# Reordering the start-up vector work: the first weight chunk's low-part split against the first token tile's normalisation

A Trainium2 kernel in Tile, reviewed for correctness before it was run.

## The reference

~~~python
import math
import jax, jax.numpy as jnp
from jax import lax
import numpy as np
D_MODEL = 1024
BATCH = 1
SEQ = 1024
DEPTH = 1
DEC_BATCH = 1
DEC_SEQ = 32
PAST_LEN = 128
CHUNK = 64
Q_BLOCK = 128
N_MEM = 256
EPS = 1e-6
DA_HEADS = 4
DA_HEAD_DIM = D_MODEL // 16
DA_VDIM = 2 * DA_HEAD_DIM
DA_QK = DA_HEADS * 2 * DA_HEAD_DIM
DA_WIDTH = DA_HEADS * DA_VDIM
ROPE_THETA = 500000.0
ROT_DIM = DA_HEAD_DIM // 4
LRU_WIDTH = D_MODEL // 4
LRU_BLOCKS = 4
LRU_BLOCK = LRU_WIDTH // LRU_BLOCKS
CONV_W = 4
LRU_C = 8.0
MX_HEADS = 4
MX_HEAD_DIM = D_MODEL // 16
MX_WIDTH = MX_HEADS * MX_HEAD_DIM
MIX_WIDTH = DA_WIDTH + LRU_WIDTH + MX_WIDTH
IN_SIZES = (DA_QK, DA_QK, DA_WIDTH, DA_WIDTH, LRU_WIDTH, LRU_WIDTH, MX_WIDTH, MX_WIDTH)
IN_WIDTH = 2 * DA_QK + 2 * DA_WIDTH + 2 * LRU_WIDTH + 2 * MX_WIDTH
kernel_name = "hybrid_diffattn_rglru_memxattn_stream_step"
def rms_norm(x, g):
    xf = x.astype(jnp.float32)
    y = xf * lax.rsqrt(jnp.mean(xf * xf, axis=-1, keepdims=True) + EPS)
    return (y * g.astype(jnp.float32)).astype(x.dtype)
def rope(x, pos):
    half = ROT_DIM // 2
    inv = ROPE_THETA ** (-jnp.arange(0, ROT_DIM, 2, dtype=jnp.float32) / ROT_DIM)
    ang = pos.astype(jnp.float32)[:, None] * inv[None, :]
    shape = (1, pos.shape[0]) + (1,) * (x.ndim - 3) + (half,)
    cos = jnp.cos(ang).reshape(shape)
    sin = jnp.sin(ang).reshape(shape)
    xr = x[..., :ROT_DIM].astype(jnp.float32)
    x1, x2 = xr[..., :half], xr[..., half:]
    rot = jnp.concatenate([x1 * cos - x2 * sin, x2 * cos + x1 * sin], axis=-1).astype(x.dtype)
    return jnp.concatenate([rot, x[..., ROT_DIM:]], axis=-1)
def split_cols(t, sizes):
    idx, acc = [], 0
    for s in sizes[:-1]:
        acc += s
        idx.append(acc)
    return jnp.split(t, idx, axis=-1)
def diff_attend(q, k, v, q_pos, k_pos, lam):
    s = jnp.einsum('bqhcd,bkhcd->bhcqk', q, k).astype(jnp.float32) * (DA_HEAD_DIM ** -0.5)
    mask = (k_pos[None, :] // CHUNK) <= (q_pos[:, None] // CHUNK)
    s = jnp.where(mask[None, None, None], s, jnp.float32(-1e30))
    p = jax.nn.softmax(s, axis=-1)
    w = p[:, :, 0] - lam * p[:, :, 1]
    return jnp.einsum('bhqk,bkhe->bqhe', w.astype(v.dtype), v)
def lru_branch(xb, conv_buf, h0, conv_w, conv_b, w_a, b_a, w_x, b_x, lru_lambda):
    B, T, W = xb.shape
    xp = jnp.concatenate([conv_buf.astype(xb.dtype), xb], axis=1)
    xc = conv_b
    for j in range(CONV_W):
        xc = xc + xp[:, j:j + T] * conv_w[j]
    new_buf = xp[:, -(CONV_W - 1):]
    xbk = xc.reshape(B, T, LRU_BLOCKS, LRU_BLOCK)
    r = jax.nn.sigmoid(jnp.einsum('btni,nij->btnj', xbk, w_a).reshape(B, T, W) + b_a)
    i = jax.nn.sigmoid(jnp.einsum('btni,nij->btnj', xbk, w_x).reshape(B, T, W) + b_x)
    log_a = -LRU_C * r.astype(jnp.float32) * jax.nn.softplus(-lru_lambda.astype(jnp.float32))
    a = jnp.exp(log_a)
    b = jnp.sqrt(-jnp.expm1(2.0 * log_a)) * (i * xc).astype(jnp.float32)
    def combine(e, l):
        return (e[0] * l[0], l[0] * e[1] + l[1])
    a_cum, h = lax.associative_scan(combine, (a, b), axis=1)
    h = h + a_cum * h0.astype(jnp.float32)[:, None, :]
    return h.astype(xb.dtype), new_buf, h[:, -1].astype(xb.dtype)
def mem_kv(mem, mem_norm_g, w_mem_kv, mx_k_norm_g):
    B, N, _ = mem.shape
    kv = rms_norm(mem, mem_norm_g) @ w_mem_kv
    k, v = split_cols(kv, (MX_WIDTH, MX_WIDTH))
    k = rms_norm(k.reshape(B, N, MX_HEADS, MX_HEAD_DIM), mx_k_norm_g)
    return k, v.reshape(B, N, MX_HEADS, MX_HEAD_DIM)
def layer(x, q_pos, past_k, past_v, conv_buf, h0, m_k, m_v, p, lambda_init, blocked):
    B, T, _ = x.shape
    hn = rms_norm(x, p['norm_g'])
    proj = hn @ p['w_in']
    dq, dk, dv, dg, lx, lg, mq, mg = split_cols(proj, IN_SIZES)
    q = rope(rms_norm(dq.reshape(B, T, DA_HEADS, 2, DA_HEAD_DIM), p['da_q_norm_g']), q_pos)
    k_new = rope(rms_norm(dk.reshape(B, T, DA_HEADS, 2, DA_HEAD_DIM), p['da_k_norm_g']), q_pos)
    v_new = dv.reshape(B, T, DA_HEADS, DA_VDIM)
    if past_k is None:
        k_all, v_all, k_pos = k_new, v_new, q_pos
    else:
        k_all = jnp.concatenate([past_k.astype(k_new.dtype), k_new], axis=1)
        v_all = jnp.concatenate([past_v.astype(v_new.dtype), v_new], axis=1)
        k_pos = jnp.arange(past_k.shape[1] + T, dtype=jnp.int32)
    f32 = jnp.float32
    lam = (jnp.exp(jnp.sum(p['lambda_q1'].astype(f32) * p['lambda_k1'].astype(f32)))
           - jnp.exp(jnp.sum(p['lambda_q2'].astype(f32) * p['lambda_k2'].astype(f32))) + lambda_init)
    if blocked:
        nb = T // Q_BLOCK
        qb = q.reshape(B, nb, Q_BLOCK, DA_HEADS, 2, DA_HEAD_DIM).transpose(1, 0, 2, 3, 4, 5)
        pb = q_pos.reshape(nb, Q_BLOCK)
        ob = lax.map(lambda a: diff_attend(a[0], k_all, v_all, a[1], k_pos, lam), (qb, pb))
        o = ob.transpose(1, 0, 2, 3, 4).reshape(B, T, DA_HEADS, DA_VDIM)
    else:
        o = diff_attend(q, k_all, v_all, q_pos, k_pos, lam)
    o = rms_norm(o, p['da_subln_g']) * (1.0 - lambda_init)
    out_a = o.reshape(B, T, DA_WIDTH) * jax.nn.silu(dg)
    hl, new_buf, h_last = lru_branch(lx, conv_buf, h0, p['lru_conv_w'], p['lru_conv_b'], p['lru_w_a'],
                                     p['lru_b_a'], p['lru_w_x'], p['lru_b_x'], p['lru_lambda'])
    out_b = hl * jax.nn.silu(lg)
    qm = rms_norm(mq.reshape(B, T, MX_HEADS, MX_HEAD_DIM), p['mx_q_norm_g'])
    sm = jnp.einsum('bqhd,bkhd->bhqk', qm, m_k.astype(qm.dtype)).astype(f32) * (MX_HEAD_DIM ** -0.5)
    pm = jax.nn.softmax(sm, axis=-1)
    om = jnp.einsum('bhqk,bkhd->bqhd', pm.astype(qm.dtype), m_v.astype(qm.dtype)).reshape(B, T, MX_WIDTH)
    out_c = om * jax.nn.silu(mg)
    y = x + jnp.concatenate([out_a, out_b, out_c], axis=-1) @ p['w_out']
    return y, k_new, v_new, new_buf, h_last
def setup_inputs(seed: int = 0) -> dict:
    key = jax.random.key(seed)
    ks = jax.random.split(key, 40)
    n = lambda i, shape, s=1.0: jax.random.normal(ks[i], shape, jnp.float32) * s
    a8 = jax.random.uniform(ks[39], (DEPTH, LRU_WIDTH), jnp.float32, 0.9, 0.999)
    a0 = a8 ** (1.0 / LRU_C)
    return {
        'x_prompt': n(0, (BATCH, SEQ, D_MODEL)),
        'x_sample': n(1, (DEC_BATCH, DEC_SEQ, D_MODEL)),
        'mem_prompt': n(2, (BATCH, N_MEM, D_MODEL)),
        'cache_diff_k': n(3, (DEPTH, DEC_BATCH, PAST_LEN, DA_HEADS, 2, DA_HEAD_DIM)),
        'cache_diff_v': n(4, (DEPTH, DEC_BATCH, PAST_LEN, DA_HEADS, DA_VDIM)),
        'cache_mem_k': n(5, (DEPTH, DEC_BATCH, N_MEM, MX_HEADS, MX_HEAD_DIM)),
        'cache_mem_v': n(6, (DEPTH, DEC_BATCH, N_MEM, MX_HEADS, MX_HEAD_DIM)),
        'state_lru_conv': n(7, (DEPTH, DEC_BATCH, CONV_W - 1, LRU_WIDTH)),
        'state_lru_h': n(8, (DEPTH, DEC_BATCH, LRU_WIDTH)),
        'norm_g': 1.0 + n(9, (DEPTH, D_MODEL), 0.02),
        'w_in': n(10, (DEPTH, D_MODEL, IN_WIDTH), D_MODEL ** -0.5),
        'da_q_norm_g': 1.0 + n(11, (DEPTH, DA_HEAD_DIM), 0.02),
        'da_k_norm_g': 1.0 + n(12, (DEPTH, DA_HEAD_DIM), 0.02),
        'lambda_q1': n(13, (DEPTH, DA_HEAD_DIM), 0.1),
        'lambda_k1': n(14, (DEPTH, DA_HEAD_DIM), 0.1),
        'lambda_q2': n(15, (DEPTH, DA_HEAD_DIM), 0.1),
        'lambda_k2': n(16, (DEPTH, DA_HEAD_DIM), 0.1),
        'da_subln_g': 1.0 + n(17, (DEPTH, DA_VDIM), 0.02),
        'lru_conv_w': n(18, (DEPTH, CONV_W, LRU_WIDTH), CONV_W ** -0.5),
        'lru_conv_b': n(19, (DEPTH, LRU_WIDTH), 0.01),
        'lru_w_a': n(20, (DEPTH, LRU_BLOCKS, LRU_BLOCK, LRU_BLOCK), LRU_BLOCK ** -0.5),
        'lru_b_a': n(21, (DEPTH, LRU_WIDTH), 0.01),
        'lru_w_x': n(22, (DEPTH, LRU_BLOCKS, LRU_BLOCK, LRU_BLOCK), LRU_BLOCK ** -0.5),
        'lru_b_x': n(23, (DEPTH, LRU_WIDTH), 0.01),
        'lru_lambda': jnp.log(a0) - jnp.log1p(-a0),
        'mem_norm_g': 1.0 + n(24, (DEPTH, D_MODEL), 0.02),
        'w_mem_kv': n(25, (DEPTH, D_MODEL, 2 * MX_WIDTH), D_MODEL ** -0.5),
        'mx_q_norm_g': 1.0 + n(26, (DEPTH, MX_HEAD_DIM), 0.02),
        'mx_k_norm_g': 1.0 + n(27, (DEPTH, MX_HEAD_DIM), 0.02),
        'w_out': n(28, (DEPTH, MIX_WIDTH, D_MODEL), MIX_WIDTH ** -0.5),
    }
def reference(x_prompt, x_sample, mem_prompt, cache_diff_k, cache_diff_v, cache_mem_k, cache_mem_v,
              state_lru_conv, state_lru_h, norm_g, w_in, da_q_norm_g, da_k_norm_g, lambda_q1, lambda_k1,
              lambda_q2, lambda_k2, da_subln_g, lru_conv_w, lru_conv_b, lru_w_a, lru_b_a, lru_w_x, lru_b_x,
              lru_lambda, mem_norm_g, w_mem_kv, mx_q_norm_g, mx_k_norm_g, w_out):
    Bp, Tp, _ = x_prompt.shape
    Bs, Ts, _ = x_sample.shape
    pos_p = jnp.arange(Tp, dtype=jnp.int32)
    pos_s = cache_diff_k.shape[2] + jnp.arange(Ts, dtype=jnp.int32)
    yp, ys = x_prompt, x_sample
    kp_l, vp_l, mkp_l, mvp_l, cp_l, hp_l = [], [], [], [], [], []
    ks_l, vs_l, cs_l, hs_l = [], [], [], []
    for l in range(DEPTH):
        p = dict(norm_g=norm_g[l], w_in=w_in[l], da_q_norm_g=da_q_norm_g[l], da_k_norm_g=da_k_norm_g[l],
                 lambda_q1=lambda_q1[l], lambda_k1=lambda_k1[l], lambda_q2=lambda_q2[l], lambda_k2=lambda_k2[l],
                 da_subln_g=da_subln_g[l], lru_conv_w=lru_conv_w[l], lru_conv_b=lru_conv_b[l],
                 lru_w_a=lru_w_a[l], lru_b_a=lru_b_a[l], lru_w_x=lru_w_x[l], lru_b_x=lru_b_x[l],
                 lru_lambda=lru_lambda[l], mx_q_norm_g=mx_q_norm_g[l], w_out=w_out[l])
        lambda_init = 0.8 - 0.6 * math.exp(-0.3 * l)
        mk_p, mv_p = mem_kv(mem_prompt, mem_norm_g[l], w_mem_kv[l], mx_k_norm_g[l])
        zbuf = jnp.zeros((Bp, CONV_W - 1, LRU_WIDTH), yp.dtype)
        zh = jnp.zeros((Bp, LRU_WIDTH), yp.dtype)
        yp, k_p, v_p, c_p, h_p = layer(yp, pos_p, None, None, zbuf, zh, mk_p, mv_p, p, lambda_init,
                                       Tp > Q_BLOCK and Tp % Q_BLOCK == 0)
        ys, k_s, v_s, c_s, h_s = layer(ys, pos_s, cache_diff_k[l], cache_diff_v[l], state_lru_conv[l],
                                       state_lru_h[l], cache_mem_k[l], cache_mem_v[l], p, lambda_init, False)
        kp_l.append(k_p); vp_l.append(v_p); mkp_l.append(mk_p); mvp_l.append(mv_p)
        cp_l.append(c_p); hp_l.append(h_p)
        ks_l.append(k_s); vs_l.append(v_s); cs_l.append(c_s); hs_l.append(h_s)
    return (yp, ys,
            jnp.stack(kp_l), jnp.stack(vp_l), jnp.stack(mkp_l), jnp.stack(mvp_l),
            jnp.stack(cp_l), jnp.stack(hp_l),
            jnp.stack(ks_l), jnp.stack(vs_l), jnp.stack(cs_l), jnp.stack(hs_l))
_first_inputs = setup_inputs
def setup_inputs(seed=0):
    import zlib
    import numpy as np
    out = dict(_first_inputs(seed))
    spreads = {}
    factors = {'norm_g': 2.772,
     'da_q_norm_g': 8.0,
     'da_k_norm_g': 3.118,
     'lambda_q1': 3.257,
     'lambda_k1': 4.928,
     'lambda_q2': 3.209,
     'lambda_k2': 4.438,
     'da_subln_g': 22.693,
     'lru_b_a': 35.099,
     'lru_b_x': 24.344,
     'mem_norm_g': 2.844,
     'mx_q_norm_g': 22.256,
     'mx_k_norm_g': 2.726,
     'lru_conv_b': 2.765}
    for name, (base, spread) in spreads.items():
        noise = np.random.default_rng([zlib.crc32(name.encode()), seed]).standard_normal(out[name].shape)
        drawn = base * np.exp(spread * noise) if base else spread * noise
        out[name] = __import__('jax').numpy.asarray(drawn.astype(out[name].dtype))
    for name, factor in factors.items():
        out[name] = (out[name] * factor).astype(out[name].dtype)
    return out
_narrow_inputs = setup_inputs
def setup_inputs(seed=0):
    out = dict(_narrow_inputs(seed))
    wider = {'da_subln_g': 3.14, 'mem_norm_g': 3.2, 'mx_q_norm_g': 5.19, 'mx_k_norm_g': 3.07}
    for name, times in wider.items():
        mean = out[name].mean()
        out[name] = (mean + times * (out[name] - mean)).astype(out[name].dtype)
    return out
_drawn_inputs = setup_inputs
def setup_inputs(seed=0):
    import zlib
    import numpy as np
    out = dict(_drawn_inputs(seed))
    spreads = {}
    factors = {}
    for name, (base, spread) in spreads.items():
        noise = np.random.default_rng([zlib.crc32(name.encode()), seed]).standard_normal(out[name].shape)
        drawn = base * np.exp(spread * noise) if base else spread * noise
        out[name] = __import__('jax').numpy.asarray(drawn.astype(out[name].dtype))
    for name, factor in factors.items():
        out[name] = (out[name] * factor).astype(out[name].dtype)
    return out
~~~

## The kernel before

This version passed the check below.

Parts that the change does not touch are left out, as marked.

~~~python
from contextlib import ExitStack
import concourse.bass as bass
import concourse.tile as tile
from concourse import mybir
from concourse.masks import make_identity
F32 = mybir.dt.float32
F32R = mybir.dt.float32r
AF = mybir.ActivationFunctionType
ALU = mybir.AluOpType
AX = mybir.AxisListType
PSUM = bass.MemoryType.PSUM
DRAM = bass.MemoryType.DRAM
P = 128
T = 1024
NS = 32
TT = T + NS
D = 1024
KT = D // P
NT = T // P
EPS = 1e-6
LAMBDA_INIT = 0.2
NEG = -1e30
E_CONST = 2.718281828459045
_ROWS = (("norm_g", 8), ("mem_norm_g", 8), ("lru_conv_w", 8), ("lru_conv_b", 2), ("lru_b_a", 2), ("lru_b_x", 2),
         ("lru_lambda", 2), ("state_lru_h", 2), ("state_lru_conv", 6), ("da_subln_g", 1))
NR = sum(c for _, c in _ROWS)
_BCAST = ("da_q_norm_g", "da_k_norm_g", "mx_q_norm_g", "mx_k_norm_g", "lambda_q1", "lambda_k1", "lambda_q2",
          "lambda_k2")
ORDER = "h0 lx lg h1 dg0 mk mq h2 h3 dg1".split()
PR = {"att": 6, "consts": 37, "evac": 11, "fetch": 1, "fetch0": 11, "gate": 53, "kq": 27, "lru": 13, "lrus": 58, "lrux": 48, "memc": 33, "meme": 47, "memo": 19, "memp": 48, "mempt": 55, "mems": 3, "mixT": 53, "mixd": 22, "normT": 16, "normT0": 34, "out": 16, "outin": 34, "silu": 18, "split": 56, "split0": 56}
TUNE = {"LAG": 0, "O": 3, "PENALTY": 1283, "S": 6, "acc": 3, "aging": 12, "lanes": 3, "tr": 4, "wACT": 455, "wDVE": 94, "wPE": 11, "wPOOL": 54, "F": 1.07, "M": 200, "twice": 127, "LAG2": 3, "mg0": 0, "mg1": 0, "mg2": 1, "mg3": 2, "mg4": 3}
LEAST = {"acc": 2, "tr": 1, "S": 2, "O": 1}
PE, ACT, DVE, POOL, SP = "PE", "ACT", "DVE", "POOL", "SP"
GET, WAIT, PRIO = "GET", "WAIT", "PRIO"
# ... lines 35 to 60 left out
class Use:
# ... lines 62 to 65 left out
    def rel(self, d, t):
        self.banks.free.append((d, t))
        self.banks.used[self.name] -= 1
class Ring:
    def __init__(self, size):
        self.size, self.pos, self.live = size, 0, []
    def take(self, n):
# ... lines 73 to 76 left out
        for o, e, d in self.live:
            hit = o < end and pos < e or skipped and o < skipped[1] and skipped[0] < e
            if hit:
                if d.d is None:
                    return None
                if d.d.t > t.t:
                    t = d.d
        self.live = [x for x in self.live if not (x[0] < end and pos < x[1])]
        ev = Event()
        self.live.append((pos, end, ev))
        self.pos = end
        return pos, t, ev
class Sched:
    HOP = {(PE, ACT): 200.0, (PE, DVE): 200.0, (DVE, ACT): 130.0, (DVE, POOL): 160.0, (DVE, PE): 230.0,
           (ACT, DVE): 152.0, (ACT, PE): 242.0, (ACT, POOL): 206.0, (POOL, DVE): 60.0, (POOL, PE): 150.0,
           (POOL, ACT): 110.0, (DVE, DVE): 57.0, (POOL, POOL): 102.0, (ACT, ACT): 150.0}
    WINDOW = {PE: TUNE["wPE"], ACT: TUNE["wACT"], DVE: TUNE["wDVE"], POOL: TUNE["wPOOL"], SP: 0.0}
# ... lines 94 to 99 left out
    def spawn(self, gen, prio):
        p = [prio, self.n, gen, None]
        self.n += 1
        self.procs.append(p)
        self._step(p, None)
    def _step(self, p, value):
        try:
            p[3] = p[2].send(value)
            while p[3][0] is PRIO:
                p[0] = p[3][1]
                p[3] = p[2].send(None)
# ... lines 111 to 113 left out
    def _settle(self):
        moved = True
        while moved:
            moved = False
            for p in sorted(self.procs, key=lambda p: (p[0], p[1])):
                r = p[3]
                if r is None:
                    continue
                if r[0] is WAIT and r[1].d is not None:
                    self._step(p, r[1].d)
                    moved = True
                elif r[0] is GET:
                    if not isinstance(r[1], Slots):
                        got = r[1].take(*r[2:])
                        if got is not None:
                            self._step(p, got)
                            moved = True
                    else:
                        n = r[2] if len(r) > 2 else 1
                        if len(r[1].free) >= n:
                            r[1].free.sort(key=lambda d: d.t)
                            got, r[1].free[:] = r[1].free[n - 1], r[1].free[n:]
                            self._step(p, got)
                            moved = True
    def _start(self, op):
        e = op[0]
        t = self.eng[e]
        for d in op[2]:
            t = max(t, d.t + self.HOP.get((d.e, e), 0.0) + (TUNE["M"] if e is PE and d.e is not PE else 0.0))
        return t
    def _ready(self, op):
        return max([0.0] + [d.t + self.HOP.get((d.e, op[0]), 0.0) for d in op[2]])
    def run(self):
        while self.procs:
            self._settle()
            best = {}
            for p in self.procs:
                if p[3][0] in (GET, WAIT):
                    continue
                t = self._start(p[3])
                best.setdefault(p[3][0], []).append((t, p[0], p[1], p))
            if not best:
                if not self.procs:
                    return
                raise RuntimeError("the processes wait for each other: " + str([p[2].__name__ for p in self.procs]))
            if ACT in best:
                best[ACT] = [(t + (TUNE["PENALTY"] if len(p[3]) > 4 and self.table not in p[3][4] else 0.0), a, b, p)
                             for t, a, b, p in best[ACT]]
            e = min(best, key=lambda e: min(best[e])[0])
            lim = min(best[e])[0] + self.WINDOW[e]
            k = TUNE["aging"]
            t, _, _, p = min((c for c in best[e] if c[0] <= lim),
                             key=lambda c: (c[1] if e is PE or not k else self._ready(c[3][3]) + c[1] * k, c[2]))
            op = p[3]
            cost = op[1] * (1.0 if e is PE else TUNE["F"])
            if len(op) > 4 and self.table not in op[4]:
                self.table = op[4][0]
                cost += 1283.0
# ... lines 172 to 177 left out
def c_act(n, ap=0, acc=False, sb=False):
    return (90.0 if sb else 51.0) + 0.833 * n + 93.0 * ap + (93.0 if acc else 0.0)
def c_dve(n, ap=0, fast=False):
    return 68.0 + (0.52 if fast else 1.042) * n + 60.0 * ap
def c_pool(n):
# ... lines 183 to 187 left out
def emit(tc, A, Y):
    nc = tc.nc
    V_, S_, G_, T_, Q_ = nc.vector, nc.scalar, nc.gpsimd, nc.tensor, nc.sync
    class Pool:
        def __init__(self, name, bufs=1, **kw):
            self.side = kw.get("side")
            self.es = ExitStack()
            self.p = self.es.enter_context(tc.tile_pool(name=name, bufs=bufs, **kw))
        def t(self, shape, name, dt=F32, bufs=None, tag=None):
            kw = {} if bufs is None else {"bufs": bufs}
            return self.p.tile(shape, dt, name=name, tag=tag or name, **kw)
        def close(self):
# ... lines 200 to 214 left out
    LO, HI = slice(0, 64), slice(64, P)
# ... lines 216 to 237 left out
    R = {}
# ... lines 239 to 243 left out
    XH = xT.t([P, KT, TT], "XH", F32R)
    XL = xT.t([P, KT, TT], "XL", F32R)
    XS = xT.t([P, KT, 2 * NS], "XS", F32R)
    wp = Pool("wp", side="left")
    WCOLS = 4480
    WH = wp.t([P, WCOLS], "WH", F32R)
    WL = wp.t([P, WCOLS], "WL", F32R)
# ... lines 251 to 256 left out
    def columns():
        d = yield from dma(rows, A["rows"], kb=22)
        g, (bank,) = yield GET, tr_s
        d = yield PE, c_pe(NR), [d, g], lambda: T_.transpose(bank[:, :NR], rows, ident[:NR, :NR])
        d = yield DVE, c_dve(NR), [d], lambda: V_.tensor_copy(pcol, bank[:, :NR])
        tr_s.rel(d, bank)
        pcol_ev.set(d)
# ... lines 264 to 279 left out
    def small_consts():
        yield WAIT, pcol_ev
        lmb = pcol[:, R["lru_lambda"]:R["lru_lambda"] + 2]
        def ts(out, in0, s1, s2, o0, o1=None):
            kw = {} if o1 is None else {"op1": o1}
            return lambda: G_.tensor_scalar(out=out, in0=in0, scalar1=s1, scalar2=s2, op0=o0, **kw)
        def tt(out, in0, in1, o):
            return lambda: G_.tensor_tensor(out=out, in0=in0, in1=in1, op=o)
        d = yield from dma(bc_in.rearrange("p i d -> p (i d)"), A["bcast"].to_broadcast([P, 512]), kb=256)
        d = yield from dma(rope_t, A["rope"], kb=144)
        for i in (1, 3):
            d = yield POOL, c_pool(64), [d], ts(bc_in[:, i, :], bc_in[:, i, :], 8.0, None, ALU.mult)
        consts_ev.set(d)
        d = yield POOL, c_pool(64), [d], tt(lamp[:, 0, :], bc_in[:, 4, :], bc_in[:, 5, :], ALU.mult)
        d = yield POOL, c_pool(64), [d], tt(lamp[:, 1, :], bc_in[:, 6, :], bc_in[:, 7, :], ALU.mult)
        d = yield DVE, c_dve(128), [d], lambda: V_.tensor_reduce(out=lam2, in_=lamp, axis=AX.X, op=ALU.add)
        d = yield POOL, c_pow(2), [d], tt(lam2, econst.to_broadcast([P, 2]), lam2, ALU.pow)
        d = yield POOL, c_pool(1), [d], tt(neglam, lam2[:, 1:2], lam2[:, 0:1], ALU.subtract)
        d = yield POOL, c_pool(1), [d], ts(neglam, neglam, LAMBDA_INIT, None, ALU.subtract)
        d = yield POOL, c_pool(1), [d], ts(spm, lmb, -1.0, 0.0, ALU.mult, ALU.max)
        d = yield POOL, c_pool(1), [d], ts(spx, lmb, 0.0, None, ALU.max)
        d = yield POOL, c_pool(1), [d], tt(spe, spm, spx, ALU.add)
        d = yield POOL, c_pool(1), [d], ts(spe, spe, -1.0, None, ALU.mult)
        d = yield POOL, c_pow(2), [d], tt(spe, econst.to_broadcast([P, 2]), spe, ALU.pow)
        d = yield POOL, c_pool(1), [d], ts(sps, spe, 2.0, None, ALU.add)
        d = yield DVE, 75.0, [d], lambda: V_.reciprocal(out=sps, in_=sps)
        d = yield POOL, c_pool(1), [d], tt(sps, sps, spe, ALU.mult)
        d = yield POOL, c_pool(1), [d], tt(spx, sps, sps, ALU.mult)
        d = yield POOL, c_pool(1), [d], ts(sp4, spx, 1.0 / 17, 1.0 / 15, ALU.mult, ALU.add)
        for m in (13, 11, 9, 7, 5, 3, 1):
            d = yield POOL, c_pool(1), [d], tt(sp4, sp4, spx, ALU.mult)
            d = yield POOL, c_pool(1), [d], ts(sp4, sp4, 1.0 / m, None, ALU.add)
        d = yield POOL, c_pool(1), [d], tt(sp4, sp4, sps, ALU.mult)
        d = yield POOL, c_pool(1), [d], ts(sp4, sp4, 2.0, None, ALU.mult)
        d = yield POOL, c_pool(1), [d], tt(sp4, sp4, spm, ALU.add)
        d = yield POOL, c_pool(1), [d], ts(sp4, sp4, 4.0, None, ALU.mult)
        d = yield POOL, c_pool(1), [d], ts(sm8, sp4, -2.0, None, ALU.mult)
        d = yield POOL, c_pool(1), [d], ts(gs, pc("da_subln_g"), (1.0 - LAMBDA_INIT) * P ** 0.5, None, ALU.mult)
        yield POOL, c_pool(1), [d], lambda: G_.memset(half, 0.5)
    ev = Pool("ev", side="left")
    xst = Pool("xst", side="left")
    rows = xst.t([NR, P], "rows")
    sq = ev.t([P, 4, 65], "sq")
    if tc:
        G_.memset(sq[:, :, 64:], 64 * EPS)
    nat_s, sq_s, slo_s, on_s = Slots(4), Slots(1), Slots(1), Slots(5)
    behind = {1: [], 2: []}
    def split(h, l, src, n, deps, eng_l=DVE, then=()):
        def high():
            S_.activation(out=h, in_=src, func=AF.Copy)
            while then:
                then.pop()()
        d = yield ACT, c_act(n), deps, high
        e, c = (V_, c_dve(n)) if eng_l == DVE else (G_, c_pool(n))
        d2 = yield eng_l, c, [d], lambda: e.tensor_tensor(out=l, in0=src, in1=h.bitcast(F32), op=ALU.subtract)
        return d2
    def split_v(vn, h, l, n, deps):
        d = yield DVE, c_dve(n, fast=True), deps, lambda: V_.tensor_copy(h, vn)
        d = yield POOL, c_pool(n), [d], lambda: G_.tensor_tensor(out=l, in0=vn, in1=h.bitcast(F32), op=ALU.subtract)
        return d
    def rsqrt(rs, ss, n, k, deps):
        d = yield POOL, c_pow(k), deps, lambda: G_.tensor_tensor(
            out=rs[:n], in0=ss[:n], in1=mhalf[:n].to_broadcast([n, k]), op=ALU.pow)
        return d
    def rsqrt_mean(rs, ss, n, k, cnt, deps):
        d = yield POOL, c_pool(k), deps, lambda: G_.tensor_scalar(
            out=rs[:n], in0=ss[:n], scalar1=1.0 / cnt, scalar2=EPS, op0=ALU.mult, op1=ALU.add)
        d = yield from rsqrt(rs, rs, n, k, [d])
        return d
    def gain_qk(n):
        return bc_in[:n, 0:2, :].rearrange("p a (o d) -> p a o d", o=1).to_broadcast([n, 2, 2, 64])
    rs_s = {}
    def head_norm(src, n, c, gain, dst, deps, sb=False, free=None, between=None):
        w = c * 64
        s3 = src.rearrange("p (c d) -> p c d", c=c)
        d3 = dst.rearrange("p (c d) -> p c d", c=c)
        slot = rs_s.setdefault(c, Slots(2))
        g0 = yield GET, sq_s
        d = yield ACT, c_act(w, sb=sb), deps + [g0], lambda: S_.activation(out=sq[:n, :c, :64], in_=s3, func=AF.Square)
        db = (yield between) if between else None
        g1 = yield GET, slot
        ss = ev.t([P, c], f"ss{c}", bufs=2)
        rs = ev.t([P, c], f"rs{c}", bufs=2)
        d = yield DVE, c_dve(w), [d, g1], lambda: V_.tensor_reduce(out=ss[:n], in_=sq[:n, :c], axis=AX.X, op=ALU.add)
        sq_s.rel(d)
        d = yield from rsqrt(rs, ss, n, c, [d])
        ds = yield DVE, c_dve(w), [d], lambda: V_.tensor_tensor(
            out=d3, in0=s3, in1=bcast(rs[:n], [n, c, 64], 2), op=ALU.mult)
        slot.rel(ds)
        if free:
# ... lines 370 to 375 left out
    def rope(dst, i, n, c, deps):
# ... lines 377 to 381 left out
        d = yield POOL, c_pool(32 * c), deps + [g], lambda: G_.tensor_tensor(out=t[:n], in0=x, in1=cs, op=ALU.mult)
        for o, a, b, op in ((0, 0, 8, ALU.subtract), (8, 8, 0, ALU.add)):
            d = yield POOL, c_pool(8 * c), [d], lambda: G_.tensor_tensor(
                out=d3[:, :, o:o + 8], in0=t[:n, :, 0, a:a + 8], in1=t[:n, :, 1, b:b + 8], op=op)
        rt_s.rel(d)
        return d
    def stacks(k, q, deps):
# ... lines 389 to 401 left out
        for o, x, y, w in lo:
            d = yield DVE, c_dve(w) + 80.0, [h], lambda: V_.tensor_tensor(out=o, in0=x, in1=y.bitcast(F32), op=ALU.subtract)
            if twice:
                to, ti = twice.pop(0)
                w = q[5]
                pool = sc.eng[POOL] + c_pool(w) < sc.eng[ACT] + c_act(w, sb=True) + TUNE["twice"]
                if pool:
                    e = yield POOL, 0.75 * c_pool(w), [h], lambda: G_.tensor_copy(to, ti)
                else:
                    e = yield ACT, c_act(w, sb=True) + 50.0, [h], lambda: S_.activation(out=to, in_=ti, func=AF.Copy)
                ready.append(e)
        return d, ready + [d]
    class Chunk:
        def __init__(self, n, srcs, scale):
            self.n, self.srcs, self.scale = n, srcs, scale
            self.ready = [Event() for _ in range(KT)]
            self.off = [None] * KT
            self.gone = [Event() for _ in range(KT)]
            self.got = [Event() for _ in range(KT)]
            self.raw = [None] * KT
            self.buf, self.ring = [WH, WL], w_ring
            self.ks = list(range(KT))
        def h(self, k, c0, n):
            return self.buf[0][:, self.off[k] + c0:self.off[k] + c0 + n]
        def l(self, k, c0, n):
            return self.buf[1][:, self.off[k] + c0:self.off[k] + c0 + n]
    def fetch_all(chs):
        for ch in chs:
            for k in ch.ks:
                if ch is chs[0]:
                    yield PRIO, 1 + 2 * (k // 4)
                    g, raw = Done(), xst.t([P, 384], f"wraw{k}")
                else:
                    g = yield GET, raw_s
                    raw = wp.t([P, 384], "wraw", bufs=3)
                o = 0
                for src in ch.srcs:
                    s = src[k * P:(k + 1) * P]
                    w = src.shape[1] if len(src.shape) == 2 else src.shape[1] * src.shape[2]
                    d = raw[:, o:o + w]
                    d = d if len(src.shape) == 2 else d.rearrange("p (c d) -> p c d", c=src.shape[1])
                    dd = yield from dma(d, s, [g], kb=w / 2)
                    o += w
                ch.raw[k] = raw
                ch.got[k].set(dd)
            yield PRIO, PR["fetch"]
    def split_all(chs):
        dp = yield WAIT, pcol_ev
        for ch in chs:
            n, scale = ch.n, ch.scale
            for k in ch.ks:
                dd = yield WAIT, ch.got[k]
                du = Done()
                if ch.ring is not w_ring:
                    du = yield WAIT, mix_up
                raw = ch.raw[k]
                ch.off[k], g, ch.gone[k] = yield GET, ch.ring, n
                h, l = ch.h(k, 0, n), ch.l(k, 0, n)
                def high():
                    S_.activation(out=h, in_=raw[:, :n], func=AF.Copy, scale=scale(k))
                    while ch is chs[0] and behind[2]:
                        behind[2].pop()()
                d = yield ACT, c_act(n, 1, sb=True), [dd, g, dp, du], high
                d = yield DVE, c_dve(n, 1), [d], lambda: V_.scalar_tensor_tensor(
                    out=l, in0=raw[:, :n], scalar=scale(k), in1=h.bitcast(F32), op0=ALU.mult, op1=ALU.subtract)
                if ch is not chs[0]:
                    raw_s.rel(d)
                ch.ready[k].set(d)
            yield PRIO, PR["split"]
    def norm_g(k):
        return pc("norm_g", k)
    XT0, XT = [Event() for _ in range(NT + 1)], [Event() for _ in range(NT + 1)]
    def mm3(out, ah, al, bh, bl, first, last, n, deps):
        yield PE, c_pe(n), deps, lambda: T_.matmul(out, ah, bh, start=first, stop=False)
        yield PE, c_pe(n), deps, lambda: T_.matmul(out, ah, bl, start=False, stop=False)
        d = yield PE, c_pe(n), deps, lambda: T_.matmul(out, al, bh, start=False, stop=last)
        return d
    def unit_nat(ch, i, c0, n, last, x_ev=None):
        e0, e1 = x_ev or (XT0, XT)
        xd = yield WAIT, e0[i]
        g, (acc,) = yield GET, acc_s
        k0, k9 = ch.ks[0], ch.ks[-1]
        for k in ch.ks:
            if k == ch.ks[4]:
                xd = yield WAIT, e1[i]
            wd = yield WAIT, ch.ready[k]
            if i < NT:
                ts = slice(i * P, (i + 1) * P)
                d = yield from mm3(acc[:, :n], XH[:, k, ts], XL[:, k, ts], ch.h(k, c0, n), ch.l(k, c0, n),
                                   k == k0, k == k9, n, [g, xd, wd])
            else:
                for j, w in enumerate((ch.h(k, c0, n), ch.l(k, c0, n))):
                    d = yield PE, c_pe(n, 64), [g, xd, wd], lambda: T_.matmul(
                        acc[:2 * NS, :n], XS[:, k, :], w, start=(k == k0 and j == 0), stop=(k == k9 and j == 1))
            if last:
                ch.gone[k].set(d)
        return acc, d
    def fold_s(acc, n, d):
        g = yield GET, slo_s
        o = ev.t([NS, 384], "s_sum")
        e = yield ACT, c_act(n), [d, g], lambda: S_.activation(out=o[:, :n], in_=acc[NS:2 * NS, :n], func=AF.Copy)
        e = yield DVE, c_dve(n), [e], lambda: V_.tensor_tensor(out=o[:, :n], in0=acc[:NS, :n], in1=o[:, :n], op=ALU.add)
        acc_s.rel(e, acc)
        return o, e
    def unit_T(ch, c0, grp, last):
        for e in XT:
            yield WAIT, e
        g, (acc,) = yield GET, acc_s
        ts = slice(grp * 352, grp * 352 + 352)
        for k in range(KT):
            wd = yield WAIT, ch.ready[k]
            d = yield from mm3(acc[:, :352], ch.h(k, c0, P), ch.l(k, c0, P), XH[:, k, ts], XL[:, k, ts],
                               k == 0, k == KT - 1, 352, [g, wd])
            if last:
                ch.gone[k].set(d)
        return acc, d
    xt_s, xss_s = Slots(4), Slots(4)
    def norm_T(src, n, dst_h, dst_l, done, extra=None, prio=None, first=None):
        g = yield GET, xt_s
        xt = xst.t([P, D], "xt", bufs=4)
        sq = dst_h if extra is None else xst.t([P, KT, P], "xjunk")
        if n < P:
            g = yield from clear(xt, D, [g])
        yield from norm_T_in(xt, sq, src, n, dst_h, dst_l, done, [g], extra, xt_s, prio, first)
    def norm_T_in(xt, sq, src, n, dst_h, dst_l, done, after=(), extra=None, slots=None, prio=None, first=None):
        d = yield from dma(xt[:n], src, list(after), kb=512)
        if prio is not None:
            yield PRIO, prio
        g2 = yield GET, xss_s
        ss = ev.t([P, 1], "ss", bufs=4)
        rs = ev.t([P, 1], "rs", bufs=4)
        def squares():
            S_.activation(out=sq[:n], in_=xt[:n].rearrange("p (k t) -> p k t", k=KT), func=AF.Square, accum_out=ss[:n])
        todo = behind.get(XT0.index(first)) if first else None
        d = yield ACT, c_act(D, 0, True), [d, g2], squares if todo is None else lambda: todo.append(squares)
        d = yield from rsqrt_mean(rs, ss, n, 1, D, [d])
        d = yield DVE, c_dve(D, 1, True), [d], lambda: V_.tensor_scalar(
            out=xt[:n], in0=xt[:n], scalar1=rs[:n], scalar2=None, op0=ALU.mult)
        xss_s.rel(d)
        for hf in range(2):
            g, (bank,) = yield GET, tr_s
            tr = bank.rearrange("p (k t) -> p k t", k=4)
            for k in range(4):
                kk = hf * 4 + k
                dt_ = yield PE, c_pe(128), [d, g], lambda: T_.transpose(
                    tr[:, k, :], xt[:, kk * P:(kk + 1) * P], ident)
            h, l = dst_h[:, hf * 4:hf * 4 + 4, :], dst_l[:, hf * 4:hf * 4 + 4, :]
            e = yield from split(h, l, tr[:, :, :n], 4 * n, [dt_], then=behind[1] if first is XT0[0] else ())
            tr_s.rel(e, bank)
            if extra is not None:
                e = yield DVE, c_dve(4 * NS), [e], lambda: V_.tensor_copy(extra[:, hf * 4:hf * 4 + 4, 0:NS], h.bitcast(F32))
                e = yield DVE, c_dve(4 * NS), [e], lambda: V_.tensor_copy(extra[:, hf * 4:hf * 4 + 4, NS:2 * NS],
                                                                         l.bitcast(F32))
            if first and hf == 0:
                first.set(e)
        if slots:
            xt_s.rel(dt_)
        done.set(e)
    low_q = {}
    def zero_halves(p, after=()):
        for key, n in ((p.side, T), (p.side + "s", NS)):
            ql = low_q[key] = p.t([P, 2, n], "QL" + key, F32R)
            yield POOL, c_pool(n) / 2, list(after), lambda: G_.memset(ql[HI, 0, :].bitcast(F32), 0.0)
            yield POOL, c_pool(n) / 2, list(after), lambda: G_.memset(ql[LO, 1, :].bitcast(F32), 0.0)
    class Head:
        def __init__(self, h, d):
            self.h, self.d = h, d
            p = kvB if h == 3 else kvA
            kv = p.t([P, 2, 2 * T], "KV", F32R)
            self.K = kv[:, 0].rearrange("p (c t) -> p c t", c=2)
            self.V = kv[:, 1].rearrange("p (b s e) -> p b s e", b=NT, s=2)
            self.QA = p.t([P, 2, T], "QA", F32R)
            self.QL = low_q[p.side]
            self.Ks = p.t([P, 2, P + NS], "Ks", F32R)
            self.Vs = p.t([P, 2, 2, P], "Vs", F32R)
            self.QAs = p.t([P, 2, NS], "QAs", F32R)
            self.QLs = low_q[p.side + "s"]
# ... lines 579 to 583 left out
    def head_evac(o, i, acc, d0):
# ... lines 585 to 598 left out
        d = yield from rope(nat[:n, :256], i, n, 4, [d])
        yk, yv = (Y["kp"], Y["vp"]) if i < NT else (Y["ks"], Y["vs"])
        ts = slice(i * P, i * P + n) if i < NT else slice(0, NS)
        o.nat_d[i] = d
# ... lines 603 to 653 left out
    def attention(o, i):
        n, h = rows_of(i), o.h
        if i < NT:
# ... lines 657 to 661 left out
            QA, QL = o.QA[:, :, i * P:(i + 1) * P], o.QL[:, :, i * P:(i + 1) * P]
# ... lines 663 to 674 left out
        for c in range(2):
            gP = yield GET, P_s[c]
            Pc.append(wk.t([P, 1024], f"P{c}", bufs=2 - c))
            if i == NT and c == 0:
                gP = yield from clear(Pc[0][:, :2 * P], 256, [gP])
            St, sd = [], []
            g, Sb = yield GET, S_s, ns
            for s, (k0, ln) in enumerate(segs):
                S = Sb[s][:, :ln]
                St.append(S)
                ks = slice(k0, k0 + ln)
                yield PE, c_pe(ln), [g, kd], lambda: T_.matmul(S[:n], QA[:, c], K[:, c, ks], start=True, stop=False)
                d = yield PE, c_pe(ln), [g, kd], lambda: T_.matmul(S[:n], QL[:, c], K[:, c, ks], start=False, stop=True)
                sd.append(d)
            for s, (k0, ln) in enumerate(segs):
                S, d = St[s], sd[s]
                if i < NT and s == ns - 1:
                    d = yield DVE, 74.0, [d], lambda: V_.memset(S[0:64, ln - 64:ln], NEG)
                d = yield DVE, c_dve(ln), [d, gm], lambda: V_.tensor_reduce(
                    out=mx[:n, c, s:s + 1], in_=S[:n], axis=AX.X, op=ALU.max, negate=True)
            if ns == 2:
                d = yield DVE, 70.0, [d], lambda: V_.tensor_tensor(
                    out=mx[:n, c, 0:1], in0=mx[:n, c, 0:1], in1=mx[:n, c, 1:2], op=ALU.min)
            for s, (k0, ln) in enumerate(segs):
                e = yield ACT, c_act(ln, 1, True), [d, gP], lambda: S_.activation(
                    out=Pc[c][:n, k0:k0 + ln], in_=St[s][:n], func=AF.Exp, bias=mx[:n, c, 0:1],
                    accum_out=sm[:n, c, s:s + 1]), ("exp",)
# ... lines 702 to 707 left out
        OP = wk.t([P, P + 1], "OP", bufs=4)
# ... lines 709 to 711 left out
        d = yield DVE, 187.0, [d], lambda: V_.scalar_tensor_tensor(
            out=cf[:n], in0=cf[:n], scalar=neglam[:n], in1=sm[:n, 0, 0:1], op0=ALU.mult, op1=ALU.mult)
        d = yield DVE, c_dve(nk, 1) + 57.0, [d], lambda: V_.scalar_tensor_tensor(
            out=Pc[0][:n, :nk], in0=Pc[1][:n, :nk], scalar=cf[:n], in1=Pc[0][:n, :nk], op0=ALU.mult, op1=ALU.add)
        P_s[1].rel(d)
        nb = len(blocks)
        O = None
        for b0 in range(0, nb, 4):
# ... lines 720 to 730 left out
            if O is None:
                gO, (Ob,) = yield GET, O_s
                O = Ob[:, :256].rearrange("p (s e) -> p s e", s=2)
            for b in bs:
                for u in (uh, ul):
                    t = yield PE, c_pe(256, n), [e, gO, vd], lambda: T_.matmul(
                        O[:n].rearrange("p s e -> p (s e)"), u[:, b - b0, :n],
                        V[:, b].rearrange("p s e -> p (s e)"),
                        start=(b == 0 and u is uh), stop=(b == nb - 1 and u is ul))
            u_s.rel(t)
        P_s[0].rel(t)
        d = yield DVE, c_dve(256), [t, gq], lambda: V_.tensor_reduce(
            out=OP[:n, :P], in_=O[:n].rearrange("p s e -> p e s"), axis=AX.X, op=ALU.add)
        O_s.rel(d, Ob)
# ... lines 745 to 753 left out
    def att_lane(items):
        while items:
            h, i = items.pop(0)
            yield WAIT, head_up[h]
            yield from attention(heads[h], i)
    def head_w(h):
        return [A["w_in"].rearrange("k (g c) -> k g c", c=512)[:, 0:3, h * P:(h + 1) * P]]
    L = 1060
# ... lines 762 to 778 left out
    def lru_pad(ft):
        XP = XPs[ft] = lru.t([P, L + 3], f"XP{ft}")
# ... lines 781 to 784 left out
    def lru_evac_x(ft, grp, acc, d):
        XP = XPs[ft]
# ... lines 787 to 797 left out
    def silu2(row, grp, acc, d):
        g = yield GET, nat_s
        w = 352
        t = ev.t([P, 512], "nat", bufs=4)
        d = yield ACT, c_act(w), [d, g], lambda: S_.activation(out=t[:, :w], in_=acc[:, :w], func=AF.Tanh, scale=0.5), ("exp", "sig")
        d = yield DVE, c_dve(w), [d], lambda: V_.scalar_tensor_tensor(out=t[:, :w], in0=t[:, :w], scalar=1.0,
                                                                      in1=acc[:, :w], op0=ALU.add, op1=ALU.mult)
        acc_s.rel(d, acc)
# ... lines 806 to 809 left out
    def lru_tails(d):
# ... lines 811 to 813 left out
        t4 = ev.t([P, 512], "nat", bufs=4)
        d = yield DVE, c_dve(P), [d, g], lambda: V_.tensor_copy(t4[:16, :P], tr[:16, :P])
        tr_s.rel(d, tr)
        for nm, r0, n in (("conv_p", 0, 6), ("conv_s", 6, 6), ("h_p", 12, 2), ("h_s", 14, 2)):
# ... lines 818 to 821 left out
    def lru_chain(ft, dx):
        XP = XPs[ft]
# ... lines 824 to 829 left out
        XC = lru.t([P, L], "XC", tag="XC")
        d = yield DVE, c_dve(L, 1, True), [dx, d0], lambda: V_.tensor_scalar(
            out=XC, in0=XP[:, 0:L], scalar1=pc("lru_conv_w", ft), scalar2=pc("lru_conv_b", ft), op0=ALU.mult, op1=ALU.add)
        for j in range(1, 4):
            d = yield DVE, c_dve(L), [d], lambda: V_.scalar_tensor_tensor(
                out=XC, in0=XP[:, j:j + L], scalar=pc("lru_conv_w", 2 * j + ft), in1=XC, op0=ALU.mult, op1=ALU.add)
        if ft == 1:
# ... lines 837 to 842 left out
        RG = lru.t([P, L], "RG")
        IG = lru.t([P, L], "IG", tag=ti)
        for g, dst, bn in ((0, RG, "lru_b_a"), (1, IG, "lru_b_x")):
            for c0, cn in ((0, 354), (354, 354), (708, 352)):
                ga, (acc,) = yield GET, acc_s
                cs = slice(c0, c0 + cn)
                d = yield from mm3(acc[:, :cn], wb["h"][:, g, ft], wb["l"][:, g, ft], XCh[:, cs], XCl[:, cs], True, True,
                                   cn, [ga, dc, wbd])
                e = yield ACT, c_act(cn, 1), [d] + rg_free[1:] * g, lambda: S_.activation(out=dst[:, cs], in_=acc[:, :cn], func=AF.Sigmoid,
                                                                       bias=pc(bn, ft)), ("sig",)
                acc_s.rel(e, acc)
        W2 = lru.t([P, L], "W2", tag="XCl")
        w = yield ACT, c_act(L, 1), [e], lambda: S_.activation(out=W2, in_=RG, func=AF.Exp, scale=sm8[:, ft:ft + 1]), ("exp",)
        d = yield ACT, c_act(L, 1), [e], lambda: S_.activation(out=RG, in_=RG, func=AF.Tanh, scale=sp4[:, ft:ft + 1]), ("exp", "sig")
        d = yield ACT, c_act(L), [d], lambda: S_.activation(out=RG, in_=RG, func=AF.Sqrt), ("sqrt",)
        e = yield POOL, c_pool(L), [e], lambda: G_.tensor_tensor(out=IG, in0=IG, in1=XC, op=ALU.mult)
        if ft == 0:
            xc_free.set(e)
        e = yield DVE, c_dve(L), [e, w], lambda: V_.scalar_tensor_tensor(out=IG, in0=W2, scalar=1.0, in1=IG,
                                                                         op0=ALU.add, op1=ALU.mult)
        d = yield POOL, c_pool(L), [d, e], lambda: G_.tensor_tensor(out=IG, in0=IG, in1=RG, op=ALU.mult)
        H = lru.t([P, L], "H", tag=th)
# ... lines 865 to 871 left out
        if ft == 1:
            sc.spawn(lru_tails(dt), PR["lru"])
        rg_free.append(d)
        yield from dma(bt_d[:, ft, :T], H[:, :T], [d], kb=512)
        d = yield from dma(bt_d[:, ft, T:], H[:, ss_], [d], kb=16)
        rg_free.append(d)
        lru_done[ft].set(d)
    NM = 256
# ... lines 880 to 899 left out
    MK = MV = MX = PT = mw = QAm = QLm = None
    def mem_start():
# ... lines 902 to 909 left out
        MK = kv[:, :1024].rearrange("p (c g t) -> p c g t", c=2, g=2)
        MV = kv[:, 1024:].rearrange("p (k h s e) -> p k h s e", k=2, h=4, s=2)
        big = mem.t([P, 4096], "PT", F32R)
        MX = big.rearrange("p (b s k t) -> p b s k t", b=2, s=2, k=KT)
        PT = big.rearrange("p (s k h t) -> p s k h t", s=2, k=2, h=4)
# ... lines 915 to 962 left out
    def mix_T(i):
        n, t0 = rows_of(i), i * P
        ds = []
        for e in lru_done + [bt_ev[i]] + [gt_ev[r, c] for r in range(4) for c in range(3)] + [mix_up]:
            x = yield WAIT, e
            ds.append(x)
        xd = yield WAIT, xfree[i]
        g = yield GET, bt_s
# ... lines 971 to 983 left out
    def mix_diff(i):
        n, t0 = rows_of(i), i * P
        d = yield WAIT, mix_up
        gd = [d]
        for e in [gt_ev[4 + r, c] for r in range(4) for c in range(3) if t0 < 352 * c + 352 and 352 * c < t0 + n]:
            x = yield WAIT, e
            gd.append(x)
        od = [d]
        for e in o_ready[i]:
            x = yield WAIT, e
            od.append(x)
        xd = yield WAIT, xfree[i]
        g = yield GET, mn_s
# ... lines 997 to 1007 left out
        for h in range(4):
            d = yield ACT, c_act(129, 0, True, True), [dl, g], lambda: S_.activation(
                out=msq[:n, h], in_=mn[:n, h], func=AF.Square, accum_out=mss[:n, h:h + 1])
        msq_s.rel(d)
# ... lines 1012 to 1016 left out
        for h in range(4):
            t = yield PE, c_pe(128), [d, g], lambda: T_.transpose(tr[:, h, :], mn[:, h, :P], ident)
        d = yield DVE, c_dve(4 * n, 1), [t, gd], lambda: V_.scalar_tensor_tensor(
            out=gt[:, :, :n], in0=tr[:, :, :n], scalar=gs, in1=gt[:, :, :n], op0=ALU.mult, op1=ALU.mult)
        tr_s.rel(d, bank)
# ... lines 1022 to 1025 left out
    def mem_probs(i, src, d, which, o_, gi, done):
# ... lines 1027 to 1042 left out
        for e in mem_ready[which, "k"]:
            x = yield WAIT, e
            dq.append(x)
        for c in range(2):
            gP = yield GET, Pm_s
# ... lines 1048 to 1053 left out
            S = Sb.rearrange("p (g k) -> p g k", g=2)
            for pr in range(2):
                yield PE, c_pe(256), dq + [g], lambda: T_.matmul(S[:n, pr, :], QAm[:, c, pr, :n], MK[:, c, pr, :],
                                                                 start=True, stop=False)
                d = yield PE, c_pe(256), dq + [g], lambda: T_.matmul(S[:n, pr, :], QLm[:, c, pr, :n], MK[:, c, pr, :],
                                                                     start=False, stop=True)
# ... lines 1060 to 1120 left out
    on_t, on_ev = {}, {}
    def out_in(todo):
        du = yield WAIT, mix_up
        for c, i in todo:
# ... lines 1125 to 1301 left out
_FLAT = {
# ... lines 1303 to 1306 left out
_OUTS = [
# ... lines 1308 to 1325 left out
def _build(arrays):
# ... lines 1327 to 1329 left out
    A, Y = {}, {}
    for name, a in arrays.items():
        A[name[3:]] = nc.dram_tensor(name, a.shape, mybir.dt.from_np(a.dtype), kind="ExternalInput").ap()
    for name, shape, _ in _OUTS:
        Y[name] = nc.dram_tensor(f"out_{name}", shape, F32, kind="ExternalOutput").ap()
# ... lines 1335 to 1352 left out
~~~

## The change

At start-up the Vector engine has to form the low part of the first weight slice and also scale the first token tile by its reciprocal RMS, and the scaling feeds the transposes that everything waits for. The change places the low-part subtraction of the first slice of the first chunk behind that scaling in the Vector queue. It does so with the existing `behind` lists: the process appends the instruction as a callable, and the scaling of token tile 0 emits it. The entries for tiles 1 and 2, which delay their squares, keep their behaviour.

~~~diff
--- before.py
+++ after.py
@@ -322,9 +322,9 @@
     sq = ev.t([P, 4, 65], "sq")
     if tc:
         G_.memset(sq[:, :, 64:], 64 * EPS)
     nat_s, sq_s, slo_s, on_s = Slots(4), Slots(1), Slots(1), Slots(5)
-    behind = {1: [], 2: []}
+    behind = {0: [], 1: [], 2: []}
     def split(h, l, src, n, deps, eng_l=DVE, then=()):
         def high():
             S_.activation(out=h, in_=src, func=AF.Copy)
             while then:
@@ -461,10 +461,12 @@
                     S_.activation(out=h, in_=raw[:, :n], func=AF.Copy, scale=scale(k))
                     while ch is chs[0] and behind[2]:
                         behind[2].pop()()
                 d = yield ACT, c_act(n, 1, sb=True), [dd, g, dp, du], high
-                d = yield DVE, c_dve(n, 1), [d], lambda: V_.scalar_tensor_tensor(
-                    out=l, in0=raw[:, :n], scalar=scale(k), in1=h.bitcast(F32), op0=ALU.mult, op1=ALU.subtract)
+                def low():
+                    V_.scalar_tensor_tensor(out=l, in0=raw[:, :n], scalar=scale(k), in1=h.bitcast(F32), op0=ALU.mult,
+                                            op1=ALU.subtract)
+                d = yield DVE, c_dve(n, 1), [d], (lambda: behind[0].append(low)) if ch is chs[0] and k == ch.ks[0] else low
                 if ch is not chs[0]:
                     raw_s.rel(d)
                 ch.ready[k].set(d)
             yield PRIO, PR["split"]
@@ -531,13 +533,16 @@
         ss = ev.t([P, 1], "ss", bufs=4)
         rs = ev.t([P, 1], "rs", bufs=4)
         def squares():
             S_.activation(out=sq[:n], in_=xt[:n].rearrange("p (k t) -> p k t", k=KT), func=AF.Square, accum_out=ss[:n])
-        todo = behind.get(XT0.index(first)) if first else None
+        todo = behind[XT0.index(first)] if first in XT0[1:3] else None
         d = yield ACT, c_act(D, 0, True), [d, g2], squares if todo is None else lambda: todo.append(squares)
         d = yield from rsqrt_mean(rs, ss, n, 1, D, [d])
-        d = yield DVE, c_dve(D, 1, True), [d], lambda: V_.tensor_scalar(
-            out=xt[:n], in0=xt[:n], scalar1=rs[:n], scalar2=None, op0=ALU.mult)
+        def scaled():
+            V_.tensor_scalar(out=xt[:n], in0=xt[:n], scalar1=rs[:n], scalar2=None, op0=ALU.mult)
+            while first is XT0[0] and behind[0]:
+                behind[0].pop()()
+        d = yield DVE, c_dve(D, 1, True), [d], scaled
         xss_s.rel(d)
         for hf in range(2):
             g, (bank,) = yield GET, tr_s
             tr = bank.rearrange("p (k t) -> p k t", k=4)
~~~

## The check

The check is the build for the chip, then a run in the instruction-level simulator with its race detector on. The run must end, and the outputs must be finite and agree with the reference within bounds. The ways it can end:

A. it passes
B. a data race: two accesses to the same memory (SBUF, PSUM or DRAM) that nothing orders, a PSUM bank conflict among them
C. a semaphore race: a wait that different increments can meet, or an increment or clear that is not ordered with a wait and can change what the wait sees
D. deadlock or hang: instructions wait on each other for ever, whether the build finds the cycle, the simulator stops, or the run times out
E. NaN or inf turns up in an output or on the way
F. wrong values: finite, but they differ from the reference by more than the check allows
G. a read of memory that was never written or still holds another tile's data, or an access out of bounds
H. the build refuses the kernel: no space, an operand or instruction that the hardware rules do not allow, or a check of the builder such as low-precision accumulation
I. the chip stops the program with an error

## The review, before the run

**When callables run.** A process yields an op. The scheduler calls its callable and then sends the `Done` back, which advances the generator to its next yield. Existing loop lambdas depend on this. One is the `T_.matmul` in `unit_nat` that reads `k`, `j` and `w`. Where the generator rebinds a name that the callable reads, late binding is harmless only while the callable runs before that rebinding.

**Least trusted place: `low` in `split_all`.** `low` reads `l`, `raw`, `h`, `k`, `n` and `scale` from the generator frame by reference. For `ch is chs[0] and k == ch.ks[0]` the op's callable only does `behind[0].append(low)`. `_step` then resumes `split_all`, which runs `ch.ready[k].set(d)` and loops, so `k` is already `ch.ks[1]`. The real call comes later, inside another process's `scaled`.

What `low()` sees at that call:
- `k` is never `ks[0]`. Even in the mildest case `scale(k)` is the `norm_g` column of the next slice, so `l0 = raw0*g1 - round(raw0*g0)`. That is finite and wrong.
- More likely the rest has moved too. `WAIT, ch.got[k]` needs only that the fetch DMA was issued in the model. The first chunk has its own `wraw{k}` tiles and priority 1 for k 0 to 3, so no slot delays it. `GET, ch.ring` succeeds at once: the ring spans 4480 columns and a slice takes at most 384. `raw`, `h` and `l` then belong to slice 1 or later.

In that likely case the deferred call writes the low part of a later slice. That slice's own `low` writes it again. The columns of `WL` for slice 0 are written by nobody. If the later slice's `high` is not emitted yet, the deferred call also reads unwritten `WH` columns.

**Consumer.** `ch.ready[ks[0]]` is set in any case. `unit_nat` then runs `mm3(..., ch.h(k, c0, n), ch.l(k, c0, n), ...)`, whose second matmul streams slice 0 of `WL`. At start-up that memory is fresh and holds NaN in the simulator. The NaN goes into the PSUM accumulator and on to q, k and v. Tile orders real accesses but cannot supply a missing write.

**If the order is the other way.** If tile 0's `scaled` is issued before the append, nothing shown drains `behind[0]` afterwards. Slice 0 of `WL` is again unwritten.

**Checked and safe.**
- `squares` has the same deferral form, but `norm_T_in` handles one tile per generator and never rebinds `sq`, `xt`, `ss` or `n`.
- `first in XT0[1:3]` selects tiles 1 and 2 as before. `first=None` and tile 0 give `todo = None`, so the new key 0 does not delay tile 0's squares.
- `scaled` runs immediately, with `xt` and `rs` of its own generator. `xss_s.rel(d)` is unchanged.
- Every other `low` runs immediately with current bindings. `raw_s.rel(d)` is only for later chunks, and the deferred slice's raw tile is not recycled through `raw_s`.
- No new tiles, banks or shapes. The `scalar_tensor_tensor` operands are unchanged.
- Semaphores come from Tile. The Vector queue is in order, and `scaled`, now ahead of the moved instruction, waits on nothing that the moved instruction produces, so no cycle appears.

**Which symptom.** The missing write is the likely case, and fresh memory reads as NaN, so non-finite values should show first. A direct report of the unwritten read is close behind. The finite case needs `scaled` to run while only `k` has moved.

A 3%, B 2%, C 1%, D 2%, E 46%, G 33%, F 11%, H 1%, I 1%

Forecast: E

## The result

The version read memory that it had not written, or went out of bounds.

~~~text
RuntimeError: Attempt to read data for sbuf tensor WL_97 (id: 14) accessed memory that's uninitialized
~~~

## The repair

A later version passed the same check. Against the failing version:

~~~diff
--- before.py
+++ after.py
@@ -456,19 +456,19 @@
                     du = yield WAIT, mix_up
                 raw = ch.raw[k]
                 ch.off[k], g, ch.gone[k] = yield GET, ch.ring, n
                 h, l = ch.h(k, 0, n), ch.l(k, 0, n)
                 def high():
                     S_.activation(out=h, in_=raw[:, :n], func=AF.Copy, scale=scale(k))
                     while ch is chs[0] and behind[2]:
                         behind[2].pop()()
                 d = yield ACT, c_act(n, 1, sb=True), [dd, g, dp, du], high
-                def low():
+                def low(l=l, raw=raw, h=h, k=k):
                     V_.scalar_tensor_tensor(out=l, in0=raw[:, :n], scalar=scale(k), in1=h.bitcast(F32), op0=ALU.mult,
                                             op1=ALU.subtract)
                 d = yield DVE, c_dve(n, 1), [d], (lambda: behind[0].append(low)) if ch is chs[0] and k == ch.ks[0] else low
                 if ch is not chs[0]:
                     raw_s.rel(d)
                 ch.ready[k].set(d)
             yield PRIO, PR["split"]
     def norm_g(k):
         return pc("norm_g", k)
~~~

## Why

The fault is the deferred call of `low` in `split_all`. The function was defined as `def low():`, so `l`, `raw`, `h` and `k` are looked up in the generator's frame when it runs, not when it is defined. For the first slice of the first chunk, the op's callable is `lambda: behind[0].append(low)`. It emits no instruction and only stores the function.

The order of events is this:
- `split_all` binds `h, l = ch.h(k, 0, n), ch.l(k, 0, n)` for slice `ch.ks[0]` and yields the low-part op. The scheduler runs the `append`.
- The generator is resumed. It runs `ch.ready[k].set(d)`, so the model treats slice 0 as split, and the loop moves on. `k`, then `raw`, then `h` and `l` are rebound to a later slice.
- Tile 0's `scaled` runs `behind[0].pop()()`. `low` now uses the later slice's `l`, so its output goes to that slice's columns of `WL`.
- Nothing else writes slice 0's low part, because the low-part op of that trip has already been spent on the `append`.

The consumer was released by the event. Through `mm3`, `unit_nat` issues `T_.matmul(out, ah, bl, start=False, stop=False)`, where `bl` is `ch.l(k, c0, n)`. For slice 0 that reads columns of `WL` never written, which matches "sbuf tensor WL_97 (id: 14) accessed memory that's uninitialized". `unit_T` also reads `ch.l`, and the message does not say which instruction stopped.

The message also limits how far the generator had gone. If only `k` had moved, slice 0 would have been written with finite wrong values. Since the low part was missing, `l` must have been rebound, so a later trip had passed its `GET`.

The repair is `def low(l=l, raw=raw, h=h, k=k):`. Default arguments are evaluated when the function is defined, so the stored function keeps slice 0's operands. `l=l` puts the write back where the reader looks. `raw=raw`, `h=h` and `k=k` are needed too: without them the right columns would receive another slice's source, high part or scale. This cures the fault. The same instruction is still emitted at the same moved place, now with the right operands.

The repair changes no order, and the repaired version passes. So `scaled` of tile 0 did run after the `append`. Had it run before, the list would have stayed full and slice 0 unwritten, default arguments or not.

The rest of the failing change stands unchanged in the repaired version: key 0 in `behind`, the conditional `append` in `split_all`, the `first in XT0[1:3]` test, and the drain in `scaled`.

The evidence leaves some things open. It does not show which slice `low` was bound to when it ran, nor whether that slice was also spoilt. `n` and `scale` are still looked up late in the repaired version. They are set once per chunk, so they are right as long as `split_all` is still in the first chunk when `scaled` runs, or the chunk it has reached uses equal values. The passing run covers the schedule it had, and no other.

## On a chip

It would do harm on a chip: the matmul would use whatever bytes lie in slice 0's columns of `WL` as the low part of the weights, so the projections of the first chunk would generally be wrong, with no fault raised by the code itself. This rests on the code. Nothing shown says what those bytes would hold on a chip, and no run on one is shown.

## The review in hindsight

The review named the cause, late binding in the stored `low`, and the consequence, that slice 0 of `WL` is written by nobody. It chose another letter. The step that went wrong is "The missing write is the likely case, and fresh memory reads as NaN, so non-finite values should show first." It held it more likely that the read of unwritten bytes would be let through and surface as a value than that the read itself would be reported. A missing write is met first at the reader, before any output that depends on it, and here the tool stopped the run on that read. The review did give G second place, at 33%.

Its other branch, in which `scaled` runs before the `append`, could not be excluded from the lines shown. The passing repair, which changes no order, excludes it.

## What to carry to other kernels

When an instruction is stored as a callable and emitted later by another process, list every name it reads and ask whether the generator rebinds that name before the emission. Bind loop variables at definition, for example as default arguments, and treat names that change only per outer loop as a separate question. Check also that the event announcing the result has not been set for a write that will land elsewhere. Here it let the reader reach columns that no instruction had written.
